# A change to a kernel

A Trainium2 kernel in Tile. Each change is traced through the code before it is run; then its result is given, and at the end why.

## The inputs

From the reference program:

~~~python
D_MODEL = 1024
BATCH = 1
SEQ = 256
DEPTH = 1
CHUNK = 64
Q_BLOCK = 128
MEM_LEN = 256
EPS = 1e-6
DA_HEADS = 4
DA_QK_DIM = D_MODEL // 16
DA_V_DIM = 2 * DA_QK_DIM
DA_QK_COLS = DA_HEADS * 2 * DA_QK_DIM
DA_WIDTH = DA_HEADS * DA_V_DIM
GLA_HEADS = 4
GLA_K_DIM = D_MODEL // 16
GLA_V_DIM = D_MODEL // 8
GLA_QK_COLS = GLA_HEADS * GLA_K_DIM
GLA_WIDTH = GLA_HEADS * GLA_V_DIM
GLA_GATE_RANK = 16
GLA_TAU = 16.0
MIX_WIDTH = DA_WIDTH + GLA_WIDTH
IN_WIDTH = 2 * DA_QK_COLS + DA_WIDTH + 2 * GLA_QK_COLS + 2 * GLA_WIDTH + GLA_GATE_RANK
CROSS_HEADS = 4
CROSS_DIM = D_MODEL // CROSS_HEADS
N_GROUPS = 4
EXPERTS_PER_GROUP = 8
N_EXPERTS = N_GROUPS * EXPERTS_PER_GROUP
TOP_K = 2
D_EXPERT = D_MODEL // 2
EXPERT_BLOCK = 128
HEAD_DIM = 64
MOBA_HEADS = 8
MOBA_BLOCK = 256
MOBA_TOPK = 3
MOBA_Q_CHUNK = 8
DSA_HEADS = 8
DSA_TOPK = 256
DSA_Q_CHUNK = 16
IDX_HEADS = 8
IDX_DIM = 64
X_HEADS = 4
X_HEAD_DIM = 128
ROPE_THETA = 10000.0
RMS_EPS = 1e-6
N_BRANCH = 3
NEG_INF = -jnp.inf
def setup_inputs(seed=0):
    out = dict(first_inputs(seed))
    for name, value in second_inputs(seed + 1).items():
        if name != "x":
            out[name + "_2"] = value
    return out
def setup_inputs(seed=0):
    import zlib
    import numpy as np
    out = dict(_drawn_inputs(seed))
    spreads = {}
    factors = {'da_q_norm': 3.73,
     'lambda_k2': 5.096,
     'da_out_norm': 2.812,
     'gla_gate_b': 3.104,
     'gla_out_norm': 3.799,
     'norm_cross': 8.0,
     'norm_mem': 8.0,
     'cross_q_norm': 8.0,
     'cross_k_norm': 6.621,
     'b_group': 8.0,
     'b_expert': 4.527,
     'g_in_2': 7.54,
     'b_merge_2': 8.0,
     'g_mem_2': 8.0,
     'g_final_2': 2.67}
    for name, (base, spread) in spreads.items():
        noise = np.random.default_rng([zlib.crc32(name.encode()), seed]).standard_normal(out[name].shape)
        drawn = base * np.exp(spread * noise) if base else spread * noise
        out[name] = __import__('jax').numpy.asarray(drawn.astype(out[name].dtype))
    for name, factor in factors.items():
        out[name] = (out[name] * factor).astype(out[name].dtype)
    return out
~~~

## The kernel

This version passes the check below. Parts that the changes do not touch are left out, as marked.

~~~python
from contextlib import ExitStack, nullcontext
import numpy as np
import concourse.bass as bass
import concourse.tile as tile
from concourse import mybir
from concourse._compat import with_exitstack
F32 = mybir.dt.float32
F32R = mybir.dt.float32r
BF = mybir.dt.bfloat16
I32 = mybir.dt.int32
U8 = mybir.dt.uint8
OP = mybir.AluOpType
AF = mybir.ActivationFunctionType
AX = mybir.AxisListType
P = 128
T = 256
D = 1024
PSUM = bass.MemoryType.PSUM
NEG = -1e30
LAM_INIT = 0.8 - 0.6
PRIO = 400
V_MIX, V_CROSS, V_MEM, V_FFN, V_IN2, V_MEM2, V_MERGE = 0, 8, 16, 24, 32, 40, 48
V_DAQ, V_DAK, V_DAO, V_GLAO, V_CQ, V_CK = 72, 73, 74, 75, 76, 78
NVEC = 80
C_ID, C_U, C_IOTA, C_ROW, C_ONE, C_COS, C_SIN, C_CAUS = 0, 128, 256, 320, 321, 449, 577, 705
NCST = 961
M_TRI, M_BLK, M_MSK, M_PAIR = 0, 384, 640, 896
NMX = 898
def shape_constants():
# ... lines 30 to 32 left out
    same = (i[:, None] // 64) == (i[None, :] // 64)
    L = (same & (i[:, None] <= i[None, :])).astype(np.float32)
# ... lines 35 to 58 left out
def tile_layers(ctx: ExitStack, tc: tile.TileContext, A, out, dbg=None, upto=99):
    nc = tc.nc
    V, S, PE, G, SP = nc.vector, nc.scalar, nc.tensor, nc.gpsimd, nc.sync
    R1, R2, R3, UT, K2A, K2B = 5, 6, 1, 8, 26, 31
    REUSE = dict(reuse_waits="tile")
    PAD_SMALL, PAD_MX, PAD_MOE = 96, 224, 96
    const = ctx.enter_context(tc.tile_pool(name="const", bufs=1))
    small = ctx.enter_context(tc.tile_pool(name="small", bufs=4))
    pads = ctx.enter_context(tc.tile_pool(name="pads", bufs=1))
    ring1 = ctx.enter_context(tc.tile_pool(name="ring1", bufs=1))
    utp = ctx.enter_context(tc.tile_pool(name="utp", bufs=1))
    wspf = ctx.enter_context(tc.tile_pool(name="wspf", bufs=1))
    pmm = ctx.enter_context(tc.tile_pool(name="pmm", bufs=4, space=PSUM))
    psm = ctx.enter_context(tc.tile_pool(name="psm", bufs=4, space=PSUM))
    st = {"ring2": None, "n": 0, "wls": [], "floor": 10 ** 9}
    ORDER = "222222uuuu11111uuu3u"
    def unit(dt=F32):
        if st["ring2"] is None:
            return ring1.tile([P, 2048], dt, tag="w1", name="w1", bufs=R1)
        r = ORDER[st["n"] % len(ORDER)]
        st["n"] += 1
        if r == "u":
            return ut((P, 2048), dt)
        if r == "1":
            return ring1.tile([P, 2048], dt, tag="w1", name="w1", bufs=R1)
        if r == "2":
            return st["ring2"].tile([P, 2048], dt, tag="w2", name="w2", bufs=R2)
        return st["ring3"].tile([P, 2048], dt, tag="w3", name="w3", bufs=R3)
    def pad(pool, nbytes):
        G.memset(pool.tile([P, nbytes // 4], F32, name="pad")[:, :1], 0.0)
    def mmp(shape=(P, 512)):
        return pmm.tile(list(shape), F32, tag="mm", name="mm")
    def smp(shape=(P, 512)):
        return psm.tile(list(shape), F32, tag="sm", name="sm")
    def tiny(n, dt=F32):
        return small.tile([P, n], dt, tag=f"t{n}", name=f"t{n}", bufs=8 if n < 32 else 3)
    def k2(shape=(P, 512), dt=F32):
        return st["k2"].tile(list(shape), dt, tag="k2", name="k2")
    def ut(shape=(P, 2048), dt=F32, name="ut"):
        return utp.tile(list(shape), dt, tag="ut", name=name, bufs=UT)
    class InOrder:
        def __init__(self, ps=None):
            self.last = None
            if ps is not None:
                V.memset(ps[(slice(None),) + (0,) * (len(ps.shape) - 2) + (slice(0, 1),)], 0.0)
        def __call__(self, *a, **k):
            with tc.issue_after(self.last.ins) if self.last else nullcontext():
                self.last = PE.matmul(*a, **k)
    def dump(name, ap):
        if dbg is not None and name in dbg:
            SP.dma_start(dbg[name], ap)
    def open_layer(n, k2n, wn):
        st["wsp"] = tc.alloc_tile_pool(name="wsp" + n, bufs=wn, **REUSE)
        st["k2"] = tc.alloc_tile_pool(name="k2" + n, bufs=k2n, **REUSE)
    def close_layer():
        for k in ("k2", "wsp"):
            st[k].release()
    def w_units(W, c0, n, k0, nd, dmas=1, before=None):
        us = []
        for k in range(k0, k0 + nd, 4):
            u = unit()
            v = u[:, :4 * n].rearrange("p (d n) -> p d n", d=4)
            c = 4 // dmas
            for i in range(0, 4, c):
                if before:
                    before(k + i, c)
                SP.dma_start(v[:, i:i + c], W[(k + i) * P:(k + i + c) * P, c0:c0 + n].rearrange("(d p) n -> p d n", p=P))
            us.append(v)
        return us
    pad(pads, PAD_SMALL)
    h = const.tile([P, 2, D], F32, name="h")
    cst = const.tile([P, NCST], F32, name="cst")
# ... lines 131 to 133 left out
    vec = const.tile([P, NVEC], F32, name="vec")
    S.dma_start(vec, A["vecT"])
    xT = ut((P, 8, T), name="xT")
    def load_T(t, src):
        return lambda d, n: SP.dma_start(t[:, d:d + n], src[:, d * T:(d + n) * T].rearrange("p (d t) -> p d t", d=n))
    us = w_units(A["w_in"], 0, 512, 0, 8, 2, load_T(xT, A["xT"]))
    mx = tc.alloc_tile_pool(name="mx", bufs=1, **REUSE)
    open_layer("a", K2A, 2)
    cstm = mx.tile([P, NMX + PAD_MX // 4], F32, name="cstm")[:, :NMX]
    wgr = mx.tile([P, 8, 32], F32, name="wgr")
    gw = mx.tile([P, 256], F32, name="gw")
    gb = mx.tile([P, 256], F32, name="gb")
    wrt = mx.tile([P, 320], F32, name="wrt")
    brt = const.tile([P, 40], F32, name="brt")
    lamv = mx.tile([P, 4, 64], F32, name="lamv")
# ... lines 149 to 153 left out
    U = cst[:, C_U:C_U + P]
    hb = const.tile([P, 26], F32, name="hb")
# ... lines 156 to 158 left out
    junk_a = const.tile([P, 512], BF, name="junk_a")
    def col(i):
        return vec[:, i:i + 1]
    def rsqrt(ss, mul, n, eps=1e-6):
        ss = ss if isinstance(ss, list) else [ss]
        x, y, q = (tiny(n * len(ss)) for _ in range(3))
        for i, v in enumerate(ss):
            xs = x[:, i * n:(i + 1) * n]
            if isinstance(eps, float):
                V.tensor_scalar(xs, v, mul, eps, op0=OP.mult, op1=OP.add)
            else:
                m = eps.shape[1]
                V.scalar_tensor_tensor(xs.rearrange("p (m k) -> p m k", m=m), v.rearrange("p (m k) -> p m k", m=m), mul,
                                       eps[:, :, None].to_broadcast([P, m, n // m]), op0=OP.mult, op1=OP.add)
        G.tensor_scalar(y.bitcast(I32), x.bitcast(I32), -0.5, float(0x5f3759df), op0=OP.mult, op1=OP.add)
        for _ in range(3):
# ... lines 175 to 179 left out
    def rsqrt2(x):
        y, q = tiny(2), tiny(2)
        V.tensor_scalar(y.bitcast(I32), x.bitcast(I32), -0.5, float(0x5f3759df), op0=OP.mult, op1=OP.add)
        for f in (3.0, 12.0, 768.0):
            for c in range(2):
                s = slice(c, c + 1)
                V.scalar_tensor_tensor(q[:, s], y[:, s], y[:, s], x[:, s], op0=OP.mult, op1=OP.mult)
            for c in range(2):
                s = slice(c, c + 1)
                V.scalar_tensor_tensor(y[:, s], q[:, s], f, y[:, s], op0=OP.subtract, op1=OP.mult)
        return y
    def row_ms(src):
        p = tiny(4)
        for b in range(2):
            S.activation(junk_a, src(0, b), AF.Square, scale=1 / 32, accum_out=p[:, 2 * b:2 * b + 1])
            V.scalar_tensor_tensor(junk_a, src(1, b), 1 / 1024, src(1, b), op0=OP.mult, op1=OP.mult,
                                   accum_out=p[:, 2 * b + 1:2 * b + 2])
        return p
    def row_stats(p):
        ss, ev = tiny(2), tiny(2)
        V.scalar_tensor_tensor(ss, p[:, 0:2], 1e-6, p[:, 2:4], op0=OP.add, op1=OP.add)
        G.tensor_scalar(ev, ss, 1e-6, None, op0=OP.mult)
        return rsqrt(ss, 1.0, 2, 0.0), ev
    def rows4(t=None):
        if t is not None:
            return lambda tt, b: t[:, tt, b * 512:(b + 1) * 512]
        ts = [[k2() for _ in range(2)] for _ in range(2)]
        return lambda tt, b: ts[tt][b]
    def load_rows(src):
        r = rows4()
        for tt in range(2):
            for b in range(2):
                SP.dma_start(r(tt, b), src[tt * P:(tt + 1) * P, b * 512:(b + 1) * 512])
        return r
    hss = {}
    def residual(ps, blk, c0=None, n=512):
        c0 = blk * 512 if c0 is None else c0
        for tt in range(2):
            hs = h[:, tt, c0:c0 + n]
            V.tensor_tensor(hs, ps[tt][:, :n], hs, op=OP.add)
        if blk == 0:
            hss["p"] = tiny(8)
        for tt in range(2):
            S.activation(junk_a[:, :n], h[:, tt, c0:c0 + n], AF.Square, scale=1 / 32,
                         accum_out=hss["p"][:, 2 * blk + tt:2 * blk + tt + 1])
        if blk == 2:
            V.tensor_tensor(hss["p"][:, 2:4], hss["p"][:, 2:4], hss["p"][:, 4:6], op=OP.add)
    def h_rs():
        ss = tiny(2)
        V.scalar_tensor_tensor(ss, hss["p"][:, 0:2], 1e-6, hss["p"][:, 2:4], op0=OP.add, op1=OP.add)
        return rsqrt2(ss)
    def scaled(xn, src, rs):
        for b in range(2):
            V.tensor_scalar(xn(0, b), src(0, b), rs[:, 0:1], None, op0=OP.mult)
            S.activation(xn(1, b), src(1, b), AF.Copy, scale=rs[:, 1:2])
        return xn
    def evac_split(hi, lo, ps, g=None):
        if g is None:
            S.activation(hi, ps, AF.Copy)
            V.tensor_tensor(lo, ps, hi.bitcast(F32), op=OP.subtract)
        else:
            st["ev"] = (S.activation(hi, ps, AF.Copy, scale=g),
                        V.scalar_tensor_tensor(lo, ps, g, hi.bitcast(F32), op0=OP.mult, op1=OP.subtract))
    def ut_pair():
        return ut((P, 8, T), F32R, "uh"), ut((P, 8, T), F32R, "ul")
    def feature_major(xn, v0, pair=None, qs=range(4)):
        uh, ul = pair or ut_pair()
        for q in qs:
            ps = smp((P, 2, T))
            for tt in range(2):
                for dd in range(2):
                    d = 2 * q + dd
                    PE.transpose(ps[:, dd, tt * P:(tt + 1) * P], xn(tt, d // 4)[:, d % 4 * P:(d % 4 + 1) * P], ident)
            for dd in range(2):
                d = 2 * q + dd
                evac_split(uh[:, d], ul[:, d], ps[:, dd], col(v0 + d))
        return uh, ul
    hsrc = rows4(h)
    def w_split(src, fill):
        d, n = src.shape[1:]
        if fill:
            wh = wspf.tile([P, d * n], F32R, tag="whf", name="whf", bufs=2)
            wl = wspf.tile([P, d * n], F32R, tag="wlf", name="wlf", bufs=2)
        else:
            wh = st["wsp"].tile([P, d * n], F32R, tag="whm", name="whm")
            wl = st["wsp"].tile([P, d * n], F32R, tag="wlm", name="wlm")
        wh = wh.rearrange("p (d n) -> p d n", d=d)
        wl = wl.rearrange("p (d n) -> p d n", d=d)
        with tc.high_priority(offset=0 if fill else max(0, min(PRIO, tc.cur_priority - st["floor"]))):
# ... lines 269 to 271 left out
        return wh, wl
    def gemm(uT, W, c0, n, form, fill=0, nd=8, ps=None, part=None, us=None, step=None, ends=None, first=None):
        uh, ul = uT
        lo, cnt = part or (0, nd)
        d0, d1 = ends or (0, nd - 1)
        nf = n // P if form == "B" else 0
        if ps is None:
            ps = [mmp((P, 2, T)) for _ in range(nf // 2)] if form == "B" else [mmp() for _ in range(2)]
        at = 0
        if us is None:
            us, at = w_units(W, c0, n, lo, cnt), lo
        step = 1 if fill else step or 2
        for k in range(0, cnt, step):
            if first:
                for dd in range(step):
                    first(lo + k + dd)
            wh, wl = w_split(us[(lo + k - at) // 4][:, (lo + k - at) % 4:(lo + k - at) % 4 + step], fill)
            ds_ = [lo + k + dd for dd in range(step)]
            if form == "A":
                for tt in range(2):
                    for dd, d in enumerate(ds_):
                        o, sl = ps[tt][:, :n], slice(tt * P, (tt + 1) * P)
                        PE.matmul(o, uh[:, d, sl], wh[:, dd], start=d == d0, stop=False)
                        PE.matmul(o, uh[:, d, sl], wl[:, dd], start=False, stop=False)
                        PE.matmul(o, ul[:, d, sl], wh[:, dd], start=False, stop=d == d1)
            else:
                for dd, d in enumerate(ds_):
                    for f in range(nf):
                        o, sl = ps[f // 2][:, f % 2], slice(f * P, (f + 1) * P)
                        PE.matmul(o, wh[:, dd, sl], uh[:, d], start=d == d0 and f % 2 == 0, stop=False,
                                  skip_group_check=True)
                        PE.matmul(o, wh[:, dd, sl], ul[:, d], start=False, stop=False, skip_group_check=True)
                        PE.matmul(o, wl[:, dd, sl], uh[:, d], start=False, stop=d == d1, skip_group_check=True)
        return ps
    class Filler:
        def __init__(self, uT, W, c0, form):
            self.a, self.form, self.ps, self.k = (uT, W, c0), form, None, 0
            self.us = w_units(W, c0, 512, 0, 8)
        def run(self, n=8):
            n = min(n, 8 - self.k)
            self.ps = gemm(*self.a, 512, self.form, fill=1, ps=self.ps, part=(self.k, n), us=self.us)
            self.k += n
    def gemm_res(uT, W, then=None, halves=(0, 1)):
        ps = [None, None]
        for half in halves:
            for blk in range(2):
                ps[blk] = gemm(uT, W, blk * 512, 512, "A", ps=ps[blk], part=(4 * half, 4),
                               ends=(4 * halves[0], 4 * halves[1] + 3))
        for blk in range(2):
            residual(ps[blk], blk)
            if then:
                then(blk)
    W_IN = A["w_in"]
    def split_T(pair, raw, v0):
        return lambda d: evac_split(pair[0][:, d], pair[1][:, d], raw[:, d], col(v0 + d))
# ... lines 327 to 330 left out
        for tt in range(2):
# ... lines 332 to 334 left out
    SP.dma_start(gb, bass.AP(tensor=A["gb"].tensor, offset=A["gb"].offset, ap=[[0, P], [1, 256]]))
# ... lines 336 to 340 left out
    msk = mx.tile([P, 256], U8, name="msk")
# ... lines 342 to 349 left out
    grT = mx.tile([P, T], F32, name="grT")
# ... lines 351 to 360 left out
    for tt in range(2):
# ... lines 362 to 364 left out
        for tt in range(2):
            V.scalar_tensor_tensor(z[:, tt], zps[:, tt], rs1[:, tt:tt + 1], gb, op0=OP.mult, op1=OP.add)
    V.scalar_tensor_tensor(az, z, -1.0, z, op0=OP.mult, op1=OP.max)
    S.activation(az, az, AF.Exp, scale=-1.0)
    S.activation(az, az, AF.Ln, bias=1.0)
# ... lines 370 to 372 left out
    SP.dma_start(lamv, bass.AP(tensor=A["lam"].tensor, offset=A["lam"].offset, ap=[[0, P], [64, 4], [1, 64]]))
# ... lines 374 to 380 left out
    for tt in range(2):
# ... lines 382 to 390 left out
    for tt in range(2):
# ... lines 392 to 401 left out
        for tt in range(2):
            V.tensor_tensor(kn_[tt], dkps[tt].rearrange("p (a b) -> p a b", a=8),
                            rk[:, 8 * tt:8 * tt + 8, None].to_broadcast([P, 8, 64]), op=OP.mult)
    Ub, ones_b = const.tile([P, P], BF, name="Ub"), const.tile([P, P], BF, name="ones_b")
# ... lines 406 to 408 left out
    SP.dma_start(brt, bass.AP(tensor=A["b_rt"].tensor, offset=A["b_rt"].offset, ap=[[0, P], [1, 40]]))
# ... lines 410 to 413 left out
    def mem_T():
        mT.extend(ut_pair())
        for d in range(8):
            split_T(mT, memt, V_MEM)(d)
        mst.extend(row_stats(row_ms(memx)))
# ... lines 419 to 422 left out
    def mem_gemm(i, n=8):
        if i not in mf:
            mf[i] = Filler(mT, A["w_ckv"], i * 512, "A")
        mf[i].run(n)
    def mem_keys(blk):
        ps = mf[blk].ps
        ss4 = tiny(4)
        mkn[blk] = kn_ = [k2((P, 2, 256)) for _ in range(2)]
        for tt in range(2):
            S.activation(kn_[tt].rearrange("p a b -> p (a b)"), ps[tt], AF.Copy)
        for tt in range(2):
            for hh in range(2):
                S.activation(junk_a[:, :256], kn_[tt][:, hh], AF.Square, accum_out=ss4[:, 2 * tt + hh:2 * tt + hh + 1])
        rk = rsqrt(ss4, 1.0 / 256, 4, mst[1])
        for tt in range(2):
            G.tensor_tensor(kn_[tt], kn_[tt], rk[:, 2 * tt:2 * tt + 2, None].to_broadcast([P, 2, 256]), op=OP.mult)
    def mem_keys_T(blk):
        kn_ = mkn[blk]
        for hh in range(2):
            pt = smp((P, 2, T))
            for tt in range(2):
                for cc in range(2):
                    PE.transpose(pt[:, cc, tt * P:(tt + 1) * P], kn_[tt][:, hh, cc * P:(cc + 1) * P],
                                 ident)
            for cc in range(2):
                S.activation(kT[2 * blk + hh][:, cc], pt[:, cc], AF.Copy, scale=col(V_CK + cc))
    def mem_values(blk):
        ps = mf[2 + blk].ps
        if blk == 0:
            vvs.append(ut((P, 4, 512), name="vv"))
        for tt in range(2):
            S.activation(vvs[0][:, 2 * tt + blk], ps[tt], AF.Copy, scale=mst[0][:, tt:tt + 1])
    dkT = []
    for tt in range(2):
        ps = smp((P, 4, P))
# ... lines 458 to 460 left out
        S.activation(x, ps, AF.Copy, scale=col(V_DAK))
        dkT.append(x)
    R1t = mx.tile([P, T], F32, name="R1t")
    ps = smp((P, 2, P))
    for tt in range(2):
# ... lines 466 to 469 left out
    lt = mx.tile([P, 64], F32, name="lt")
# ... lines 471 to 475 left out
    nlam = const.tile([P, 1], F32, name="nlam")
# ... lines 477 to 516 left out
    def diff_pT(tt):
        pT = []
        for kt in range(tt + 1):
            ps = smp((P, 4, P))
            for hd in range(4):
                PE.transpose(ps[:, hd], smt[tt][hd][0][:, kt * P:(kt + 1) * P], ident)
            p = k2((P, 4, P))
            S.activation(p, ps, AF.Copy)
            pT.append(p)
        pTd.append(pT)
# ... lines 527 to 537 left out
    for tt in range(2):
        S.activation(gv[tt], vps2[tt], AF.Copy, scale=rs1[:, tt:tt + 1])
    diff_scores(1)
    aT = [k2((P, 4, P)) for _ in range(2)]
    for tt in range(2):
# ... lines 543 to 555 left out
    for tt in range(2):
        ps = smp((P, 2, P))
# ... lines 558 to 563 left out
    for tt in range(2):
        S.activation(dv[tt], dps[tt], AF.Copy, scale=rs1[:, tt:tt + 1])
# ... lines 566 to 569 left out
        ps = smp((P, 2, P))
# ... lines 571 to 586 left out
    for tt in range(2):
# ... lines 588 to 617 left out
    for tt in range(2):
        ps = smp((P, 4, P))
# ... lines 620 to 627 left out
    for tt in range(2):
        t = k2()
        S.activation(t, gps2[tt], AF.Tanh, scale=hr1[:, tt:tt + 1])
        V.scalar_tensor_tensor(t, t, 1.0, gps2[tt], op0=OP.add, op1=OP.mult)
        gt.append(t)
    for tt in range(2):
# ... lines 634 to 640 left out
    for tt in range(2):
# ... lines 642 to 648 left out
    ch = cl = None
    def cat(b, src, g, tt):
        ps = smp((P, 4, P))
        for hd in range(4):
            PE.transpose(ps[:, hd], src[:, hd], ident)
        sl = (slice(None), slice(4 * b, 4 * b + 4), slice(tt * P, (tt + 1) * P))
        evac_split(ch[sl], cl[sl], ps, g)
    ch, cl = ut_pair()
    for tt in range(2):
        cat(1, og[tt], hb[:, 25:26], tt)
    for tt in range(2):
        cat(0, da[tt], hb[:, 24:25], tt)
    uc = []
    def uc_half(b):
        uc[:] = feature_major(hsrc, V_CROSS, uc or None, range(2 * b, 2 * b + 2))
# ... lines 664 to 672 left out
        ps = gemm(uc, A["w_cq"], blk * 512, 512, "B")
# ... lines 674 to 685 left out
        for tt in range(2):
# ... lines 687 to 696 left out
        for tt in range(2):
# ... lines 698 to 717 left out
    for hd in range(4):
        ps = smp((P, 2, T))
        for tt in range(2):
            for mt in range(2):
                PE.transpose(ps[:, mt, tt * P:(tt + 1) * P], pt_in[hd][tt][:, mt * P:(mt + 1) * P], ident)
        p = wspf.tile([P, 2, T], F32, tag="whf", name="p", bufs=2)
        S.activation(p, ps, AF.Copy)
        ps = smp((P, 2, T))
# ... lines 726 to 733 left out
    def by_chunk(t):
        return lambda tt, d: t[:, tt, d * P:(d + 1) * P]
    def rows_T(xfT, x, b):
        for q in range(2 * b, 2 * b + 2):
            ps = smp((P, 2, T))
            for tt in range(2):
                for dd in range(2):
                    d = 2 * q + dd
                    PE.transpose(ps[:, dd, tt * P:(tt + 1) * P], x(tt, d), ident)
            S.activation(xfT[:, 2 * q], ps[:, 0], AF.Copy, scale=col(V_FFN + 2 * q))
            V.tensor_scalar(xfT[:, 2 * q + 1], ps[:, 1], col(V_FFN + 2 * q + 1), None, op0=OP.mult)
    def logits(b):
        rows_T(xfT, by_chunk(h), b)
        if b == 0:
            lps.append(smp((P, 2, 40)))
        for d in range(4 * b, 4 * b + 4):
            for tt in range(2):
                st["busy"] = PE.matmul(lps[0][:, tt], xfT[:, d, tt * P:(tt + 1) * P], wrt[:, d * 40:(d + 1) * 40],
                                       start=d + tt == 0, stop=d == 7, skip_group_check=True)
    gemm_res((oh, ol), A["w_co"], logits)
    dump("h2", h)
    close_layer()
# ... lines 756 to 758 left out
    moeg = tc.alloc_tile_pool(name="moeg", bufs=1, **REUSE)
    moeb = tc.alloc_tile_pool(name="moeb", bufs=1, **REUSE)
    st["ring3"] = tc.alloc_tile_pool(name="ring3", bufs=1, **REUSE)
    st["ring2"] = tc.alloc_tile_pool(name="ring2", bufs=1, **REUSE)
    def mt(shape, name, dt=F32):
        return moeb.tile([P] + list(shape), dt, name=name)
    def bc(ap, n):
        return ap[:, :, None].to_broadcast([P, 2, n])
    xnt = moeg.tile([P, 2, D], F32, name="xn")
    rs = row_stats(hss["p"])[0]
    for b in range(2):
        for tt in range(2):
            S.activation(rows4(xnt)(tt, b), hsrc(tt, b), AF.Copy, scale=rs[:, tt:tt + 1])
    xn = by_chunk(xnt)
    idle = smp()
    for i in range(3):
        with tc.issue_after(st["busy"].ins):
            st["busy"] = PE.matmul(idle, ident, cst[:, :512], start=True, stop=True)
    lg = mt([2, 40], "lg")
    for tt in range(2):
# ... lines 779 to 784 left out
    for tt in range(2):
# ... lines 786 to 790 left out
    for tt in range(2):
        V.max(top[:, tt], mle[:, tt])
    V.tensor_copy(vale[:, :, :2], top[:, :, :2])
    for tt in range(2):
        V.match_replace(ml2[:, tt], vale[:, tt], mle[:, tt], 1e37)
    M = mt([2, 32], "M", BF)
    V.tensor_scalar(M, ml2, 1e36, None, op0=OP.is_gt)
    pps = smp((P, 2, 32))
    with tc.issue_after(st["busy"].ins):
        PE.matmul(pps[:, 0], Ub, M[:, 0], start=True, stop=True)
    PE.matmul(pps[:, 1], ones_b, M[:, 0], start=True, stop=False)
# ... lines 802 to 805 left out
    def gather(q, half):
        if half == 0:
            Dm = moeg.tile([P, 2, 4, 32], F32, tag="Dm", name="Dm", bufs=2)
# ... lines 809 to 811 left out
            sel[q] = (Dm, moeg.tile([P, 8, P], F32, tag="xg", name="xg", bufs=2))
        Dm, xg = sel[q]
        for d0 in (4 * half, 4 * half + 2):
# ... lines 815 to 819 left out
            V.tensor_scalar(xg[:, d0], ps[:, 0], col(V_FFN + d0), None, op0=OP.mult)
            S.activation(xg[:, d0 + 1], ps[:, 1], AF.Copy, scale=col(V_FFN + d0 + 1))
    gather(0, 0)
    eg, se, pg = mt([2, 4], "eg"), mt([2], "se"), mt([2], "pg")
    V.tensor_tensor(eg, lg[:, :, :4], vals[:, :, 0:1].to_broadcast([P, 2, 4]), op=OP.subtract)
    S.activation(eg, eg, AF.Exp)
    V.tensor_reduce(se, eg, axis=AX.X, op=OP.add)
    gate, den = mt([2, 32], "gate"), mt([2], "den")
    V.tensor_tensor(gate, mle, vale[:, :, 0:1].to_broadcast([P, 2, 32]), op=OP.subtract)
    S.activation(gate, gate, AF.Exp)
    V.tensor_tensor(gate, gate, M, op=OP.mult)
    V.tensor_reduce(den, gate, axis=AX.X, op=OP.add)
    V.tensor_tensor(den, den, se, op=OP.mult)
    V.reciprocal(pg, den)
    V.tensor_tensor(gate, gate, bc(pg, 32), op=OP.mult)
    V.tensor_scalar(over, pos, 32.5, None, op0=OP.is_gt)
    V.tensor_tensor(over, over, gate, op=OP.mult)
    cps = smp((P, 64))
    for tt in range(2):
        PE.matmul(cps[:32, 0:1], M[:, tt], ones_b[:, :1], start=tt == 0, stop=tt == 1)
    flag = moeb.tile([32, 1], F32, name="flag")
    V.tensor_scalar(flag, cps[:32, 0:1], 32.5, None, op0=OP.is_gt)
    cps = smp((P, 64))
    PE.matmul(cps[:32, 0:1], U[:32, :32], flag, start=True, stop=True)
    ohr = moeb.tile([32, 32], F32, name="ohr")
    V.tensor_scalar(ohr, iota[:32], cps[:32, 0:1], flag, op0=OP.is_equal, op1=OP.mult)
    cps = smp((P, 64))
    PE.matmul(cps[:1, :32], cst[:32, C_ROW:C_ROW + 1], ohr, start=True, stop=True)
    PE.matmul(cps[:1, 32:33], flag, ones[:32, :1], start=True, stop=True)
    lst = moeb.tile([1, 33], I32, name="lst")
    pad(moeb, PAD_MOE)
    V.tensor_copy(lst, cps[:1, :33])
    loads, loaded = [], []
    def chained():
        return tc.issue_after(st["dma"].ins) if 0 < len(loaded) < len(ORDER) else nullcontext()
    def add_gu(q, k):
        def go(g, j):
            u = unit().rearrange("p (d n) -> p d n", d=4)
            with chained():
                st["dma"] = SP.dma_start(u, A[g][4 * q + j, 4 * k * P:(4 * k + 4) * P, :].rearrange("(p d) n -> p d n", p=P))
            return [u]
        loads.extend([lambda g=g, j=j: go(g, j) for g in ("w_e_gate", "w_e_up") for j in range(4)])
    PARTS = ((0, 512), (512, 256), (768, 256))
    def add_dn(q, k, fine):
        def src(j):
            return A["w_e_down"][4 * q + j, 2 * k * P:2 * (k + 1) * P, :].rearrange("(p c) n -> p (c n)", p=P)
        def go(j):
            u = unit()
            with chained():
                st["dma"] = SP.dma_start(u, src(j))
            return [u]
        def go_fine():
            us = [unit() for _ in range(4)]
            for c0, n in PARTS:
                for j in range(4):
                    SP.dma_start(us[j][:, 2 * c0:2 * (c0 + n)], src(j)[:, 2 * c0:2 * (c0 + n)])
            return us
        loads.extend([go_fine] if fine else [lambda j=j: go(j) for j in range(4)])
    for q in range(8):
        for k in range(2):
            add_gu(q, k)
        for k in range(2):
            add_dn(q, k, fine=q == 7 and k == 1)
    def fetch(n):
        while len(loaded) < n:
            loaded.extend(loads.pop(0)())
    def weights(n):
        st["i"] += n
        fetch(st["i"])
        return loaded[st["i"] - n:st["i"]]
    st["i"] = 0
    fetch(len(ORDER))
    def silu_mul(o, gp, up, t):
        S.activation(t, gp, AF.Tanh, scale=0.5)
        V.scalar_tensor_tensor(t, t, 1.0, gp, op0=OP.add, op1=OP.mult)
        V.scalar_tensor_tensor(o, t, 0.5, up, op0=OP.mult, op1=OP.mult)
    def experts(q):
        Dm, xg = sel[q]
        gp, up = mmp(), mmp()
        for k in range(2):
            for g, ps in enumerate((gp, up)):
                us = weights(4)
                for dd in range(4):
                    d = 4 * k + dd
                    for j in range(4):
                        PE.matmul(ps[32 * j:32 * j + 32], xg[:, d, 32 * j:32 * j + 32], us[j][:, dd],
                                  start=d == 0, stop=d == 7, tile_position=(0, 32 * j))
                if q == 0 and k == g == 0:
# ... lines 908 to 910 left out
        t = wspf.tile([P, 512], F32, tag="whf", name="mt", bufs=2)
        silu_mul(t, gp, up, t)
        ps = smp((P, 4, P))
        for c in range(4):
            PE.transpose(ps[:, c], t[:, c * P:(c + 1) * P], ident)
        hT = moeg.tile([P, 4, P], F32, tag="hT", name="hT", bufs=1)
        S.activation(hT, ps, AF.Copy)
        V.tensor_tensor(Dm, Dm, gate[:, :, 4 * q:4 * q + 4, None].to_broadcast([P, 2, 4, 32]), op=OP.mult)
        ps = smp((P, 2, P))
        for tt in range(2):
            PE.transpose(ps[:, tt], Dm[:, tt].rearrange("p e s -> p (e s)"), ident)
        DT = moeg.tile([P, 2, P], F32, tag="DT", name="DT", bufs=1)
        V.tensor_copy(DT, ps)
        parts = PARTS if q == 7 else ((0, 512), (512, 512))
        dn = [mmp() for _ in parts]
        def down(us, k, cc, b):
            c = 2 * k + cc
            c0, n = parts[b]
            for j in range(4):
                w = us[j][:, 2 * c0:2 * (c0 + n)].rearrange("p (b c n) -> p c b n", c=2, n=256 if c0 else 512)[:, cc]
                PE.matmul(dn[b][32 * j:32 * j + 32, :n], hT[:, c, 32 * j:32 * j + 32], w, start=c == 0, stop=c == 3,
                          tile_position=(0, 32 * j))
        def rows(b):
            c0, n = parts[b]
            o = wspf.tile([P, 512], F32, tag="wlf", name="eo", bufs=2)
            S.activation(o[:, :n // 2], dn[b][:, :n // 2], AF.Copy)
            V.tensor_copy(o[:, n // 2:n], dn[b][:, n // 2:n])
            ps = []
            for tt in range(2):
                ps.append(smp())
                PE.matmul(ps[tt][:, :n], DT[:, tt], o[:, :n], start=True, stop=True)
            if q == 7:
                residual(ps, b, c0, n)
                u2r[:] = feature_major(hsrc, V_IN2, u2r or None, range(c0 // 256, (c0 + n) // 256))
            else:
                for tt in range(2):
                    hs = h[:, tt, c0:c0 + n]
                    V.tensor_tensor(hs, ps[tt], hs, op=OP.add)
        if q < 7:
            for k in range(2):
                us = weights(4)
                for cc in range(2):
                    for b in range(2):
                        down(us, k, cc, b)
            for b in range(2):
                rows(b)
        else:
            us = [weights(4), weights(4)]
            for b in range(3):
                for k in range(2):
                    for cc in range(2):
                        down(us[k], k, cc, b)
                rows(b)
    def overflow():
        xfT = ut((P, 8, T), name="xfo")
        ow = moeg.tile([P, 2, 512], F32, tag="xg", name="ow", bufs=2)
        hd_ = [wspf.tile([P, 2, T], F32, tag="wlf", name="eo", bufs=2) for _ in range(2)]
        for t in [xfT, ow] + hd_:
            G.memset(t[:, 0, :1], 0.0)
        n_over = nc.values_load(lst[0:1, 32:33], min_val=0, max_val=15)
        with tc.If(n_over > 0, preferred_fallthrough_block=False):
            with tc.For_i(0, n_over, 1) as i:
                e = nc.values_load(lst[0:1, bass.ds(i, 1)], min_val=0, max_val=31)
                for b in range(2):
                    rows_T(xfT, xn, b)
                gc = mt([2], "gc")
                V.tensor_copy(gc, over[:, :, bass.ds(e, 1)].rearrange("p a b -> p (a b)"))
                pss = [[mmp((P, 2, T)) for _ in range(2)] for _ in range(2)]
                for g, W in enumerate((A["w_e_gate"], A["w_e_up"])):
                    for k in range(4):
                        G.dma_start(ow, W[bass.ds(e, 1), (k // 2) * 512:(k // 2) * 512 + 512, :]
                                     .rearrange("o (p d) n -> p (o d) n", p=P)[:, k % 2 * 2:k % 2 * 2 + 2])
                        for dd in range(2):
                            d = 2 * k + dd
                            for c in range(4):
                                PE.matmul(pss[g][c // 2][:, c % 2], ow[:, dd, c * P:(c + 1) * P], xfT[:, d],
                                          start=d == 0 and c % 2 == 0, stop=d == 7, skip_group_check=True)
                for f in range(2):
                    silu_mul(hd_[f], pss[0][f], pss[1][f], hd_[f])
                dn = [[mmp() for _ in range(2)] for _ in range(2)]
                for c in range(4):
                    w = A["w_e_down"][bass.ds(e, 1), c // 2 * T:(c // 2 + 1) * T, :].rearrange("o (p c) n -> p (o c n)", c=2)
                    G.dma_start(ow[:, 0], w[:, c % 2 * 512:c % 2 * 512 + 512])
                    G.dma_start(ow[:, 1].rearrange("p (b n) -> p b n", b=2),
                                w[:, 1024:].rearrange("p (b c n) -> p b c n", b=2, c=2)[:, :, c % 2])
                    for tt in range(2):
                        for b in range(2):
                            PE.matmul(dn[tt][b], hd_[c // 2][:, c % 2, tt * P:(tt + 1) * P], ow[:, b], start=c == 0, stop=c == 3)
                for tt in range(2):
                    for b in range(2):
                        hs = h[:, tt, b * 512:(b + 1) * 512]
                        V.scalar_tensor_tensor(hs, dn[tt][b], gc[:, tt:tt + 1], hs, op0=OP.mult, op1=OP.add)
    m2 = {}
    def mem2_in():
        t = ut((P, 2, D))
        for tt in range(2):
            SP.dma_start(t[:, tt], A["mem_2"][tt * P:(tt + 1) * P])
        m2["x"] = rows4(t)
    def mem2_T():
        m2["T"] = feature_major(scaled(m2["x"], m2["x"], row_stats(row_ms(m2["x"]))[0]), V_MEM2)
    xkv = []
    def mem2_k():
        xkv.append(ut((P, 4, 512), name="xkv"))
        ps = gemm(m2["T"], A["w_mem_kv_2"], 0, 512, "B", fill=1)
        for f in range(2):
            S.activation(xkv[0][:, f], ps[f].rearrange("p a b -> p (a b)"), AF.Copy)
    def mem2_v():
        ps = gemm(m2["T"], A["w_mem_kv_2"], 512, 512, "A", fill=1)
        for tt in range(2):
            S.activation(xkv[0][:, 2 + tt], ps[tt], AF.Copy)
    u2r = []
    for q in range(8):
        experts(q)
        if 1 < q < 6:
            (mem2_in, mem2_T, mem2_k, mem2_v)[q - 2]()
        if q == 0:
            fetch(st["i"] + 12)
            overflow()
    dump("h3", h)
    xkT = [xkv[0][:, f].rearrange("p (a b) -> p a b", a=2) for f in range(2)]
    xv = [xkv[0][:, 2 + tt] for tt in range(2)]
    st["ring2"].release()
    st["ring3"].release()
    st["ring2"] = None
    moeb.release()
    moeg.release()
    if upto <= 3:
        return
    open_layer("b", K2B, 2)
    W2 = A["w_in_2"]
    rs2 = h_rs()
    V.tensor_scalar(rs2, rs2, -1.0 / 8192, None, op0=OP.mult)
    u2 = feature_major(scaled(rows4(), hsrc, rs2), V_IN2)
    trig = k2((P, 2, 2, 64))
    for tt in range(2):
        V.tensor_scalar(trig[:, 0, tt], cst[:, C_COS + 64 * tt:C_COS + 64 * tt + 64], rs2[:, tt:tt + 1], None, op0=OP.mult)
        V.tensor_scalar(trig[:, 1, tt], cst[:, C_SIN + 64 * tt:C_SIN + 64 * tt + 64], rs2[:, tt:tt + 1], None, op0=OP.mult)
    def rope(o, ps, tt, late=False):
        n = ps.shape[1]
        cos = trig[:, 0, tt] if late else cst[:, C_COS + 64 * tt:C_COS + 64 * tt + 64]
        sin = trig[:, 1, tt] if late else cst[:, C_SIN + 64 * tt:C_SIN + 64 * tt + 64]
        cos, sin = (t[:, None, :].to_broadcast([P, n, 64]) for t in (cos, sin))
        a, b = k2((P, n, 64)), k2((P, n, 64))
        V.tensor_tensor(a, ps, cos, op=OP.mult)
        V.tensor_tensor(b, ps, sin, op=OP.mult)
        V.tensor_tensor(o[:, :, :32], a[:, :, :32], b[:, :, 32:], op=OP.add)
        V.tensor_tensor(o[:, :, 32:], a[:, :, 32:], b[:, :, :32], op=OP.add)
    def heads(ps):
        return ps.rearrange("p (a b) -> p a b", b=64)
    def roped_T(c0):
        ps = gemm(u2, W2, c0, 512, "A")
        r = []
        for tt in range(2):
            o = k2((P, 8, 64))
            rope(o, heads(ps[tt]), tt)
            r.append(pairs_T(o))
        return r
    def pairs_T(o):
        pt = smp((P, 4, P))
        for p in range(4):
            PE.transpose(pt[:, p], o[:, 2 * p:2 * p + 2].rearrange("p a b -> p (a b)"), ident)
        x = k2((P, 4, P))
        S.activation(x, pt, AF.Copy)
        return x
    ps0 = gemm(u2r, W2, 4096, 320, "A")
    ps1 = gemm(u2r, W2, 4416, 264, "A")
    iqT, wq = [], []
    ikT = k2((P, T))
    for tt in range(2):
# ... lines 1080 to 1085 left out
        V.tensor_scalar(w, ps1[tt][:, 256:264], rs2[:, tt:tt + 1], float(8.0 ** -1.5), op0=OP.mult, op1=OP.mult)
        wq.append(w)
        iqT.append(pairs_T(o))
        pt = smp((P, P))
        PE.transpose(pt, ik2.rearrange("p a b -> p (a b)"), ident)
# ... lines 1091 to 1093 left out
    for tt in range(2):
        nk = (tt + 1) * P
        acc = accs[tt]
        for p0 in range(0, 4, 4 // (tt + 1)):
# ... lines 1098 to 1104 left out
            for r in range(2):
                rl = k2((P, n, nk))
                S.activation(rl, pss[r], AF.Relu)
                for p in range(n):
                    g = 2 * (p0 + p) + r
                    if p0 + p + r == 0:
                        V.tensor_scalar(acc, rl[:, p], wq[tt][:, g:g + 1], 0.0, op0=OP.mult, op1=OP.add)
                    else:
                        V.scalar_tensor_tensor(acc, rl[:, p], wq[tt][:, g:g + 1], acc, op0=OP.mult, op1=OP.add)
        V.tensor_tensor(acc, acc, cst[:, C_CAUS + 256 - nk:C_CAUS + 256], op=OP.add)
    def top64(tt, n):
        for _ in range(n):
            t8 = tiny(8)
            V.max(t8, accs[tt])
            V.match_replace(accs[tt], t8, accs[tt], -3e38)
    def top_mask(tt):
        nk = (tt + 1) * P
        V.tensor_scalar(dmask[tt], accs[tt], -2e38, NEG, op0=OP.is_ge, op1=OP.mult)
        V.tensor_tensor(dmask[tt], dmask[tt], cst[:, C_CAUS + 256 - nk:C_CAUS + 256], op=OP.min)
    def gate_T(c0):
        ps = gemm(u2, W2, c0, 512, "B")
        r = []
        for f in range(2):
            t = k2((P, 2, T))
            S.activation(t, ps[f], AF.Tanh, scale=0.5)
            V.scalar_tensor_tensor(t, t, 1.0, ps[f], op0=OP.add, op1=OP.mult)
            r.append(t)
        return r
    def split4(ps2, sg):
        yh = [k2((P, 2, T), F32R) for _ in range(2)]
        yl = [k2((P, 2, T), F32R) for _ in range(2)]
        for f in range(2):
            y = k2((P, 2, T))
            V.scalar_tensor_tensor(y, ps2[f], 0.5, sg[f], op0=OP.mult, op1=OP.mult)
            S.activation(yh[f], y, AF.Copy)
            V.tensor_tensor(yl[f], y, yh[f].bitcast(F32), op=OP.subtract)
        return yh, yl
    class Chunks:
        def __init__(self, ts):
            self.ts = ts
        def __getitem__(self, ix):
            p, d = ix[0], ix[1]
            return self.ts[d // 2][(p, d % 2) + tuple(ix[2:])]
    def attend(qT, kT, v, masks):
        pT = [[None] * 2 for _ in range(2)]
        for tt in range(2):
# ... lines 1151 to 1196 left out
    def plain(c0):
        ps = gemm(u2, W2, c0, 512, "A")
        r = []
        for tt in range(2):
            x = k2()
            S.activation(x, ps[tt], AF.Copy)
            r.append(x)
        return r
# ... lines 1205 to 1214 left out
        up = gemm((Chunks(y[0]), Chunks(y[1])), W, blk * 512, 512, "B", nd=4)
# ... lines 1216 to 1235 left out
    for tt in range(2):
# ... lines 1237 to 1240 left out
    xqT = [k2((P, 2, T)) for _ in range(2)]
    ps = gemm(u2, W2, 4680, 512, "B")
    for f in range(2):
        S.activation(xqT[f], ps[f], AF.Copy)
    xgt = gate_T(5192)
    e = [[None] * 2 for _ in range(4)]
    isc = float(128.0 ** -0.5)
    for tt in range(2):
# ... lines 1249 to 1266 left out
    for hd in range(4):
        ps = smp((P, 2, T))
        for tt in range(2):
            for m in range(2):
                PE.transpose(ps[:, m, tt * P:(tt + 1) * P], e[hd][tt][:, m * P:(m + 1) * P], ident)
        p = k2((P, 2, T))
        S.activation(p, ps, AF.Copy)
        if hd % 2 == 0:
            ys.append(smp((P, 2, T)))
        for m in range(2):
            PE.matmul(ys[hd // 2][:, hd % 2], xv[m][:, hd * P:(hd + 1) * P], p[:, m], start=m == 0, stop=m == 1)
# ... lines 1278 to 1280 left out
    for blk in range(2):
        branch(0, ym, A["w_up_moba_2"], blk, True)
        branch(1, yd, A["w_up_dsa_2"], blk, False)
        branch(2, yx, A["w_up_cross_2"], blk, False)
    uu = ut_pair()
    for q in range(4):
        sl = slice(2 * q, 2 * q + 2)
        S.activation(uu[0][:, sl], uacc[:, sl], AF.Copy, scale=0.5)
        V.scalar_tensor_tensor(uu[1][:, sl], uacc[:, sl], 0.5, uu[0][:, sl].bitcast(F32), op0=OP.mult, op1=OP.subtract)
    gemm_res(uu, A["w_out_2"])
    dump("h4", h)
    gfin = ut((P, 2, D), name="gfin")[:, 0]
    S.dma_start(gfin, bass.AP(tensor=A["g_final"].tensor, offset=A["g_final"].offset, ap=[[0, P], [1, D]]))
    hg = [k2() for _ in range(2)]
    for tt in range(2):
# ... lines 1296 to 1298 left out
    for tt in range(2):
        S.activation(hg[tt], hg[tt], AF.Copy, scale=rs[:, tt:tt + 1])
        SP.dma_start(out[tt * P:(tt + 1) * P, :512], hg[tt])
        o = k2()
        V.scalar_tensor_tensor(o, h[:, tt, 512:], rs[:, tt:tt + 1], gfin[:, 512:], op0=OP.mult, op1=OP.mult)
        SP.dma_start(out[tt * P:(tt + 1) * P, 512:], o)
    close_layer()
def pack(inputs):
    f = {k: np.asarray(v) for k, v in inputs.items()}
    c, m = shape_constants()
    row = lambda *n: [f[k].reshape(-1) for k in n]
    vecs = np.concatenate(row("norm_mix", "norm_cross", "norm_mem", "norm_ffn", "g_in_2", "g_mem_2", "b_merge_2",
                              "da_q_norm", "da_q_norm", "da_k_norm", "da_k_norm", "da_out_norm", "gla_out_norm",
                              "cross_q_norm", "cross_k_norm")).reshape(NVEC, P)
    woven = lambda w, c: w.reshape(32, -1, c, P, w.shape[-1]).transpose(0, 1, 3, 2, 4).reshape(w.shape)
    chunks = lambda w: np.ascontiguousarray(w.reshape(8, P, -1).transpose(1, 0, 2).reshape(P, -1))
    feature = lambda x: x.T.reshape(8, P, T).transpose(1, 0, 2).reshape(P, -1)
    a = {
        "x": f["x"][0], "mem": f["mem"][0], "mem_2": f["mem_2"][0],
        "xT": feature(f["x"][0]), "memT": feature(f["mem"][0]), "vecT": vecs.T, "cst": c, "cstm": m,
        "lam": np.concatenate([f[k] for k in ("lambda_q1", "lambda_k1", "lambda_q2", "lambda_k2")], 0),
        "gw": np.tile(np.pad(f["gla_gate_w"][0], ((0, 16), (0, 0))), (4, 1)), "gb": f["gla_gate_b"],
        "w_gr": chunks(np.pad(f["w_in"][0][:, 3072:3088], ((0, 0), (0, 16)))),
        "w_rt": chunks(np.concatenate([f["w_group"][0], np.zeros((D, 4), np.float32), f["w_expert"][0]], 1)),
        "b_rt": np.concatenate([f["b_group"][0], np.full(4, -3e38, np.float32), f["b_expert"][0]])[None],
        "g_final": f["g_final_2"][None],
    }
    for k in ("w_in", "w_o", "w_cq", "w_ckv", "w_co", "w_e_gate", "w_e_up", "w_e_down", "w_in_2", "w_mem_kv_2",
              "w_up_moba_2", "w_up_dsa_2", "w_up_cross_2", "w_out_2"):
        a[k] = f[k][0]
    for k in ("w_e_gate", "w_e_up"):
        a[k] = woven(a[k], 4)
    w = a["w_e_down"].reshape(32, 2, 2, P, D).transpose(0, 1, 3, 2, 4)
    a["w_e_down"] = np.concatenate([w[..., i:j].reshape(32, 2, P, -1) for i, j in ((0, 512), (512, 768), (768, D))],
                                   -1).reshape(32, 512, D)
    return {k: np.ascontiguousarray(v) for k, v in a.items()}
_INS = ("x", "mem", "mem_2", "xT", "memT", "vecT", "cst", "cstm", "lam", "gw", "gb", "w_gr", "w_rt", "b_rt", "g_final",
        "w_in", "w_o", "w_cq", "w_ckv", "w_co", "w_e_gate", "w_e_up", "w_e_down", "w_in_2", "w_mem_kv_2",
        "w_up_moba_2", "w_up_dsa_2", "w_up_cross_2", "w_out_2")
def kernel(**inputs):
    import concourse.bacc as bacc
    from concourse.bass_utils import run_bass_kernel_spmd
    arrays = pack(inputs)
    nc = bacc.Bacc("TRN2", target_bir_lowering=False, num_devices=1)
    A = {k: nc.dram_tensor(k, arrays[k].shape, mybir.dt.from_np(arrays[k].dtype), kind="ExternalInput").ap()
         for k in _INS}
    out = nc.dram_tensor("out", (T, D), F32, kind="ExternalOutput").ap()
    with tile.TileContext(nc) as tc:
        tile_layers(tc, A, out)
    r = run_bass_kernel_spmd(nc, [{k: arrays[k] for k in _INS}], core_ids=[0])
    return r.results[0]["out"].reshape(1, T, D)
~~~

## The check

Each version is built for the chip and then run in the instruction-level simulator with its race detector on. The run must end, and the outputs must be finite and agree with the reference within bounds. A version can fail by a data race, a semaphore race, a deadlock, NaN or inf, wrong values, a read of memory that it has not written, or a refusal by the build. The simulator fills memory that was never written with NaN and refuses most reads of bytes that still belong to an earlier tile. Tile gives a tile its slot at its first write; tiles of one tag take their slots in the order in which the code first writes them, while other ready work may be reordered; a deadlock over slots is found when the kernel is built.

## Change 1, to the kernel above

~~~diff
--- before.py
+++ after.py
@@ -81,9 +81,13 @@
             return ut((P, 2048), dt)
         if r == "1":
             return ring1.tile([P, 2048], dt, tag="w1", name="w1", bufs=R1)
-        if r == "2":
-            return st["ring2"].tile([P, 2048], dt, tag="w2", name="w2", bufs=R2)
         return st["ring3"].tile([P, 2048], dt, tag="w3", name="w3", bufs=R3)
+    def unit_pair():
+        if ORDER[st["n"] % len(ORDER)] + ORDER[(st["n"] + 1) % len(ORDER)] == "22":
+            st["n"] += 2
+            t = st["ring2"].tile([P, 4096], F32, tag="w2", name="w2", bufs=R2 // 2)
+            return t, [t[:, :2048], t[:, 2048:]]
+        return None, [unit(), unit()]
     def pad(pool, nbytes):
         G.memset(pool.tile([P, nbytes // 4], F32, name="pad")[:, :1], 0.0)
     def mmp(shape=(P, 512)):
@@ -852,29 +856,26 @@
     loads, loaded = [], []
     def chained():
         return tc.issue_after(st["dma"].ins) if 0 < len(loaded) < len(ORDER) else nullcontext()
+    def go(src):
+        t, us = unit_pair()
+        for u, w in [(t, src)] if t is not None else zip(us, (src[:, :2048], src[:, 2048:])):
+            with chained():
+                st["dma"] = SP.dma_start(u, w)
+        return us
     def add_gu(q, k):
-        def go(g, j):
-            u = unit().rearrange("p (d n) -> p d n", d=4)
-            with chained():
-                st["dma"] = SP.dma_start(u, A[g][4 * q + j, 4 * k * P:(4 * k + 4) * P, :].rearrange("(p d) n -> p d n", p=P))
-            return [u]
-        loads.extend([lambda g=g, j=j: go(g, j) for g in ("w_e_gate", "w_e_up") for j in range(4)])
+        loads.extend([lambda g=g, j=j: [u.rearrange("p (d n) -> p d n", d=4) for u in go(A[g][2 * q + j, k])]
+                      for g in ("w_gate_2", "w_up_2") for j in range(2)])
     PARTS = ((0, 512), (512, 256), (768, 256))
     def add_dn(q, k, fine):
         def src(j):
             return A["w_e_down"][4 * q + j, 2 * k * P:2 * (k + 1) * P, :].rearrange("(p c) n -> p (c n)", p=P)
-        def go(j):
-            u = unit()
-            with chained():
-                st["dma"] = SP.dma_start(u, src(j))
-            return [u]
         def go_fine():
-            us = [unit() for _ in range(4)]
+            us = [u for _ in range(2) for u in unit_pair()[1]]
             for c0, n in PARTS:
                 for j in range(4):
                     SP.dma_start(us[j][:, 2 * c0:2 * (c0 + n)], src(j)[:, 2 * c0:2 * (c0 + n)])
             return us
-        loads.extend([go_fine] if fine else [lambda j=j: go(j) for j in range(4)])
+        loads.extend([go_fine] if fine else [lambda j=j: go(A["w_down_2"][2 * q + j, k]) for j in range(2)])
     for q in range(8):
         for k in range(2):
             add_gu(q, k)
@@ -1009,20 +1010,28 @@
     def mem2_T():
         m2["T"] = feature_major(scaled(m2["x"], m2["x"], row_stats(row_ms(m2["x"]))[0]), V_MEM2)
     xkv = []
-    def mem2_k():
-        xkv.append(ut((P, 4, 512), name="xkv"))
-        ps = gemm(m2["T"], A["w_mem_kv_2"], 0, 512, "B", fill=1)
-        for f in range(2):
-            S.activation(xkv[0][:, f], ps[f].rearrange("p a b -> p (a b)"), AF.Copy)
-    def mem2_v():
-        ps = gemm(m2["T"], A["w_mem_kv_2"], 512, 512, "A", fill=1)
-        for tt in range(2):
-            S.activation(xkv[0][:, 2 + tt], ps[tt], AF.Copy)
+    def mem2_kv(i):
+        if i == 0:
+            xkv.append(ut((P, 4, 512), name="xkv"))
+        u = unit()
+        SP.dma_start(u, A["w_mem_kv_2"][i])
+        us = u.rearrange("p (d n) -> p d n", d=8)
+        if i < 2:
+            ps = gemm(m2["T"], None, 0, 256, "B", fill=1, us=[us[:, :4], us[:, 4:]])
+            S.activation(xkv[0][:, i], ps[0].rearrange("p a b -> p (a b)"), AF.Copy)
+        else:
+            ps = gemm(m2["T"], None, 0, 256, "A", fill=1, us=[us[:, :4], us[:, 4:]])
+            for tt in range(2):
+                S.activation(xkv[0][:, 2 + tt, (i - 2) * 256:(i - 1) * 256], ps[tt][:, :256], AF.Copy)
     u2r = []
     for q in range(8):
         experts(q)
-        if 1 < q < 6:
-            (mem2_in, mem2_T, mem2_k, mem2_v)[q - 2]()
+        if q == 1:
+            mem2_in()
+        if q == 2:
+            mem2_T()
+        if 2 < q < 7:
+            mem2_kv(q - 3)
         if q == 0:
             fetch(st["i"] + 12)
             overflow()
@@ -1326,15 +1335,18 @@
     for k in ("w_in", "w_o", "w_cq", "w_ckv", "w_co", "w_e_gate", "w_e_up", "w_e_down", "w_in_2", "w_mem_kv_2",
               "w_up_moba_2", "w_up_dsa_2", "w_up_cross_2", "w_out_2"):
         a[k] = f[k][0]
+    a["w_mem_kv_2"] = a["w_mem_kv_2"].reshape(8, P, 4, 256).transpose(2, 1, 0, 3).reshape(4, P, 2048)
     for k in ("w_e_gate", "w_e_up"):
         a[k] = woven(a[k], 4)
     w = a["w_e_down"].reshape(32, 2, 2, P, D).transpose(0, 1, 3, 2, 4)
     a["w_e_down"] = np.concatenate([w[..., i:j].reshape(32, 2, P, -1) for i, j in ((0, 512), (512, 768), (768, D))],
                                    -1).reshape(32, 512, D)
+    for k in ("gate", "up", "down"):
+        a[f"w_{k}_2"] = a["w_e_" + k].reshape(16, 2, 2, P, 2048).transpose(0, 2, 3, 1, 4).reshape(16, 2, P, 4096)
     return {k: np.ascontiguousarray(v) for k, v in a.items()}
 _INS = ("x", "mem", "mem_2", "xT", "memT", "vecT", "cst", "cstm", "lam", "gw", "gb", "w_gr", "w_rt", "b_rt", "g_final",
-        "w_in", "w_o", "w_cq", "w_ckv", "w_co", "w_e_gate", "w_e_up", "w_e_down", "w_in_2", "w_mem_kv_2",
-        "w_up_moba_2", "w_up_dsa_2", "w_up_cross_2", "w_out_2")
+        "w_in", "w_o", "w_cq", "w_ckv", "w_co", "w_e_gate", "w_e_up", "w_e_down", "w_gate_2", "w_up_2", "w_down_2", "w_in_2",
+        "w_mem_kv_2", "w_up_moba_2", "w_up_dsa_2", "w_up_cross_2", "w_out_2")
 def kernel(**inputs):
     import concourse.bacc as bacc
     from concourse.bass_utils import run_bass_kernel_spmd
~~~

### Trace

1. The diff, hunk by hunk.
   - `unit()` loses its `"2"` branch, so a `"2"` position now falls through to `ring3`, tag `w3`, `bufs=R3`=1.
   - `unit_pair()` is new: on "22" it gives one [P,4096] tile, tag `w2`, bufs 3; otherwise it calls `unit()` twice.
   - `go(src)` issues one DMA per pair tile or two per split pair. `add_gu`, `add_dn` and `go_fine` use pairs.
   - `mem2_k`/`mem2_v` become `mem2_kv(0..3)`, each with one `unit()` of 256 weight columns. The calls move: `mem2_in` after q=1, `mem2_T` after q=2, `mem2_kv` after q=3..6.
   - `pack` re-lays `w_mem_kv_2` and adds `w_gate_2`, `w_up_2`, `w_down_2`; `_INS` lists them.

2. Space of `w2`. Before: 6 × 8192 = 49152 B per partition. After: 3 × 16384 = 49152 B. There is no growth. Other rings keep their sizes; `mem2_kv` uses the 8192 B unit.

3. Layout of `w_gate_2`. `woven` gives, per expert, [2 (k), P, 4, 512], so each (expert, k) is [P,2048]. `.reshape(16, 2, 2, P, 2048).transpose(0, 2, 3, 1, 4)` gives [pair, k, P, expert in pair, 2048]. `A[g][2 * q + j, k]` is [P,4096], its first half expert 4q+2j and its second 4q+2j+1. Two entries give us[0..3] as experts 4q..4q+3. This agrees with `us[j][:, dd]` after the rearrange into d=4.

4. Layout of `w_down_2`. `w_e_down` per expert is 512×1024 = 2 × P × 2048, and the old source `2*k*P:2*(k+1)*P` viewed as "(p c) n -> p (c n)" is that same [P,2048] block. `go_fine` still reads `w_e_down`, which stays in `_INS`. The columns agree with `PARTS`.

5. Layout of `w_mem_kv_2`: `reshape(8, P, 4, 256).transpose(2, 1, 0, 3)` gives block i, row p, (d, n) = W[dP+p, 256i+n]. The view d=8 cut at `[:, :4]` and `[:, 4:]` fits `us[(lo + k - at) // 4]` with at=0, step 1. Form B at n=256 has nf=2 and one PSUM tile, copied into `xkv[0][:, i]`, the former f=i. Form A writes `ps[tt][:, :256]` into columns (i-2)*256 onward of half 2+tt. Slices i=0..3 cover all of `xkv`. The passed `W=None` is not read, because `us` is given.

6. DMA chaining. With no load yet, `0 < len(loaded)` is false, so `st["dma"]` is set before it is used. The source `[P,4096]` and tile `[P,4096]` match. Split pairs receive `src[:, :2048]` and `src[:, 2048:]`. Each byte is written before the rearranged view is read.

7. Does a `"2"` ever reach `unit()`? ORDER is positions 0-5 `2`, 6-9 `u`, 10-14 `1`, 15-17 `u`, 18 `3`, 19 `u`. Initially `fetch(20)` takes pairs (0,1),(2,3),(4,5), all "22", and ends with (18,19) = `3`,`u`. Each expert group consumes 24 units. After q=0, n=24, then `fetch(36)` brings n=36. At the end of q=1, q=2, q=3, n is 48, 72, 96. All starts are even, so the six `2` positions always pair. Up to here the fallthrough is not met.

8. First `mem2_kv(0)` after q=3: n=96, position 16, `u`; n becomes 97. The old code took two units per call and kept n even. Now q=4 starts odd:
   - first `go` of `weights(4)`: n=97, positions 17,18 = "u3": one `ut`, one `w3`; n=99.
   - second `go`: n=99, positions 19,0 = "u2": not "22", so `unit()` gives `ut`, then `unit()` at position 0 falls to `ring3`; n=101.
   
   The group for gate, k=0 of q=4 is therefore [ut, w3, ut, w3], while `R3` is 1.

9. Can the two `w3` tiles of one group take turns? The second tile (j=3) is first written by its DMA, which needs the slot of the first tile (j=1). That slot is free after all of its readers, the matmuls at j=1 for dd=0,1,2,3. The code writes the matmuls as `for dd in range(4)` outside `for j in range(4)`:
   - dd=0: j=0, j=1, j=2, then j=3, which reads the second `w3` tile.
   - dd=1: j=0, j=1, which still reads the first `w3` tile.
   
   In this order, matmul (0,3) waits for the second DMA, the DMA waits for matmul (3,1), and matmul (3,1) stands behind (0,3). That is a cycle.

10. Could the scheduler lift (1,1), (2,1), (3,1) over (0,3)? They touch different weight tiles and partitions 32-63 against 96-127, so the data alone allows it. All write the same PSUM tile `ps`, however, one bank. Dependencies of Tile are at bank level, and two TensorE instructions in one bank are kept in queue order. With such an order edge, (1,1) may not pass (0,3), and the cycle stands. If the tracking were by exact partitions, ready matmuls could pass and the slot would be freed; the existence of `InOrder` leaves some room for that. The Trainium skill's TensorE page says MATMULs start and complete in program order, so the hardware does not undo an emitted order.

11. Later trips. `mem2_kv(1)` at n=121, position 1, gets `w3` alone; its readers finish within its own gemm. q=5 starts at 122, even, pairs whole. `mem2_kv(2)` at 146 takes `u`; q=6 starts at 147. Its group at 155-158 holds one `w3`, and the group at 159-162 another `w3` plus a pair tile; these follow one another without a double use in one group. In q=4, positions 5,6 (n=105,106) give a lone `w3` in its group. The only double use is the one in step 8.

12. Slots of `ut` (8). `m2["T"]` holds two and `xkv` one during q=4..6. A group takes at most four `u`, so seven in all. After `mem2_kv(3)` the pair ends, and `u2r` takes two in q=7. No cycle follows from this tag.

13. Weighing. Layouts, space and values agree. The place that fails is the odd count left by a single `unit()` in `mem2_kv(0)`: it shifts the pairs, and the removed `"2"` branch sends j=3 of q=4 to the one-slot ring that j=1 still holds. The forecast is a slot deadlock found while building. The doubt left is whether same-bank matmuls on separate partitions may be reordered; if they may, the version would pass with a stall only.

Verdict before the run: it deadlocks (chance of passing: 30 in 100).

### Result

The version deadlocked.

~~~text
DeadlockException: Deadlock detected!
Tile Dm_4163 (needed by I-4164, InstTensorTensor from kernel.py::814) is waiting for a slot of tag 'Dm' (without tag= or offset=, a tile's tag is its name) of pool 'moeg' (bufs=2); all of that tag's slots are held by Dm_3578, Dm_3868.
Tile w3_3829 (needed by I-3831, InstDMACopy from kernel.py::863) is waiting for a slot of tag 'w3' (without tag= or offset=, a tile's tag is its name) of pool 'ring3' (bufs=1); all of that tag's slots are held by w3_3825.
Tile ut_3910 (needed by I-3912, InstDMACopy from kernel.py::863) is waiting for a slot of tag 'ut' (without tag= or offset=, a tile's tag is its name) of pool 'utp' (bufs=8); all of that tag's slots are held by uh_3490, ul_3491, ut_3824, ut_3828, ut_3887, ut_3890, ut_3891, xkv_3737.
Tile w1_4181 (needed by I-4183, InstDMACopy from kernel.py::863) is waiting for a slot of tag 'w1' (without tag= or offset=, a tile's tag is its name) of pool 'ring1' (bufs=5); all of that tag's slots are held by w1_3911, w1_3914, w1_3915, w1_3967, w1_3968.
Tile w2_4284 (needed by I-4285, InstDMACopy from kernel.py::863) is waiting for a slot of tag 'w2' (without tag= or offset=, a tile's tag is its name) of pool 'ring2' (bufs=3); all of that tag's slots are held by w2_4119, w2_4121, w2_4266.
If the tiles on a line above must be live at the same time, raise bufs= for their tag or give some of them another tag.
  line 1358, in kernel: with tile.TileContext(nc) as tc:
~~~

## Trying a fix

Step 8 found it: w3_3829, weight j=3, waits for the only `ring3` slot, held by w3_3825, weight j=1, with ut_3824 and ut_3828 between them. The repair must keep `st["n"]` even; `mem2_kv` is its only odd consumer, so its block leaves the rotation.

~~~diff
--- before.py
+++ after.py
@@ -1014,5 +1014,5 @@
         if i == 0:
             xkv.append(ut((P, 4, 512), name="xkv"))
-        u = unit()
+        u = ut()
         SP.dma_start(u, A["w_mem_kv_2"][i])
         us = u.rearrange("p (d n) -> p d n", d=8)
~~~

Now `st["n"]` advances by 24 per expert group, so groups of four start at positions 0, 4, 8, 12 or 16; all "2" positions pair and no group holds two `w3`. The risk moves to `ut`: `uh`, `ul`, `xkv` and the block make four. A weight group adds at most three after the block is released. In q=7, four weight tiles, `u2r` and `xkv` make seven of eight. A hidden second fault remains possible. Chance of passing: 88 in 100.

The patched version passed the check.

The patched version passed in the simulator, not on a chip. That bears out the even count and the eight `ut` slots. It cures the fault, but the `mem2_kv` blocks leave the rotation over the rings and draw on `ut` alone. One place to mend remains: `unit()` still sends a "2" to `ring3` without complaint, so another odd caller could meet the fault again. The try misplaces one tile: only `ut_3828`, weight j=2, lies between the two `w3` tiles, while `ut_3824`, weight j=0, comes before both.

## Why change 1 failed

The rule comes from the code: a group whose tiles are read in turn, dd outer and j inner, by matmuls into one bank of one PSUM tile, cannot hold two live tiles of a one-slot tag. Before the change nothing could break it: every position was taken singly, `mem2_k` and `mem2_v` took two units each, and a "2" had its own branch with six slots.

On a chip. The build stops while the instructions are being ordered, so no program exists and nothing reaches a chip.

The trace in hindsight. The forecast before the run was right. Steps 8 and 9 decided it. One count is false. Step 11 says "The only double use is the one in step 8". The last group of q=4, the down group k=1, takes n = 117 to 120, positions 17, 18, 19 and 0, which is [ut, w3, ut, w3] again. The build stops at the first one, so the second is not reached; the patched version has neither. In answer to step 10's doubt, the scheduler did not free the slot by lifting the j=1 matmuls. That step's reason holds: Tile gives two TensorE accesses to one bank of one tile queue order, an order edge without a wait, though the message does not say why the matmuls were not lifted.

To carry over. When ring positions are taken in pairs from a shared counter, check every remaining single call for parity, and where an odd start sends a position whose branch was removed; then count live tiles per consuming group against that tag's bufs.
